# A change to a kernel

A Trainium2 kernel in raw Bass. Each change is traced through the code before it is run; then its result is given, and at the end why.

## The inputs

From the reference program:

~~~python
D_MODEL = 1024
BATCH = 1
SEQ = 256
DEPTH = 1
SB_HEADS = 8
SB_HEAD_DIM = 64
MLA_HEADS = 8
QK_NOPE_DIM = 64
QK_ROPE_DIM = 32
V_HEAD_DIM = 64
Q_LORA_RANK = 256
KV_LORA_RANK = 128
SB_WIDTH = SB_HEADS * SB_HEAD_DIM
MLA_WIDTH = MLA_HEADS * V_HEAD_DIM
D_MIX = SB_WIDTH + MLA_WIDTH
IN_COLS = 3 * SB_WIDTH + Q_LORA_RANK + KV_LORA_RANK + QK_ROPE_DIM
D_FF = 2816
CONV_WIDTH = 3
PLE_DIM = 256
Q_BLOCK = 128
ROPE_THETA = 10000.0
NORM_EPS = 1e-6
MAX_POS_OFFSET = 4096
CHUNK = 64
D_MIX_2 = D_MODEL
C_CONV = D_MIX_2 // 4
CONV_WIDTH_2 = 31
N_HEADS = 8
HEAD_DIM = 64
D_ATT = N_HEADS * HEAD_DIM
D_Q_LAT = 256
D_KV_LAT = 128
IDX_HEADS = 8
IDX_DIM = 64
TOPK_MAX = 256
C_POOL = D_MIX_2 // 4
POOL_WINDOWS = (2, 4, 8, 16)
POOL_GROUP = C_POOL // 4
N_GROUPS = 4
EXPERTS_PER_GROUP = 8
N_EXPERTS = N_GROUPS * EXPERTS_PER_GROUP
D_EXPERT = 512
MOE_BLOCK = 128
EPS = 1e-6
IN_SPLITS = (C_CONV, C_CONV, D_Q_LAT, D_KV_LAT, IDX_HEADS * IDX_DIM, IDX_DIM, IDX_HEADS, C_POOL)
def setup_inputs(seed=0):
    out = dict(first_inputs(seed))
    for name, value in second_inputs(seed + 1).items():
        if name != "x":
            out[name + "_2"] = value
    return out
def setup_inputs(seed=0):
    import zlib
    import numpy as np
    out = dict(_drawn_inputs(seed))
    spreads = {}
    factors = {'conv_b': 6.183,
     'g_ple_gate': 5.526,
     'b_ple_gate': 8.0,
     'norm1_g_2': 8.0,
     'conv_b_2': 52.749,
     'conv_ln_g_2': 8.0,
     'conv_ln_b_2': 50.986,
     'q_norm_g_2': 8.0,
     'kv_norm_g_2': 8.0,
     'w_uq_2': 3.159,
     'w_uk_2': 3.061,
     'pool_scale_2': 5.623,
     'norm2_g_2': 5.33,
     'router_g_b_2': 8.0,
     'router_e_b_2': 8.0}
    for name, (base, spread) in spreads.items():
        noise = np.random.default_rng([zlib.crc32(name.encode()), seed]).standard_normal(out[name].shape)
        drawn = base * np.exp(spread * noise) if base else spread * noise
        out[name] = __import__('jax').numpy.asarray(drawn.astype(out[name].dtype))
    for name, factor in factors.items():
        out[name] = (out[name] * factor).astype(out[name].dtype)
    return out
~~~

## The kernel

This version passes the check below. Parts that the changes do not touch are left out, as marked.

~~~python
import math
import itertools
import concourse.bass as bass
from concourse import mybir
from contextlib import ExitStack
import numpy as np
F32 = mybir.dt.float32
F32R = mybir.dt.float32r
I32 = mybir.dt.int32
ALU = mybir.AluOpType
ACT = mybir.ActivationFunctionType
AX = mybir.AxisListType
S = 256
# ... lines 14 to 16 left out
SLOT = 4096
# ... lines 18 to 32 left out
NCOLS = 0
# ... lines 34 to 36 left out
CONSTS = [("ident", 128), ("ntri", 128), ("ones", 128), ("freq", 1), ("sign", 1), ("rev", 16), ("iota", 32), ("rcount", 512)]
CON = {}
NCON = 0
# ... lines 40 to 48 stand in the diff
POOL_WO = {("lo", 0, 2), ("lo", 1, 5), ("lo", 1, 7)}
POOL_UP = {("lo", 0, k) for k in (0, 1, 2, 3, 5, 7)} | {("lo", j, k) for j in range(1, 11) for k in (3, 7)}
# ... lines 51 to 56 left out
class Issue:
    def __init__(self, ins):
        self.ins = ins
    def then_inc(self, signal, *key):
        signal.value += signal.step
        signal.at[key[0] if len(key) == 1 else key] = signal.value
        if self.ins is not None:
            self.ins.then_inc(signal.sem, signal.step)
        return (signal.sem, signal.value)
class Program:
# ... lines 67 to 69 left out
    def wait_ge(self, *marks):
        for mark in marks:
            if mark is None:
                continue
            sem, value = mark
            if value > self.passed.get(id(sem), 0):
                self.passed[id(sem)] = value
                if self.e is not None:
                    self.e.wait_ge(sem, value)
    def matmul(self, o, l, r, start, stop):
        return Issue(self.e and self.e.matmul(o, l, r, start=start, stop=stop, skip_group_check=True))
    def transpose(self, o, i, ident):
        return Issue(self.e and self.e.transpose(o, i, ident))
    def activation(self, o, i, f, **kw):
        return Issue(self.e and self.e.activation(o, i, f, **kw))
    def copy(self, o, i, scale=1.0):
        return Issue(self.e and self.e.activation(o, i, ACT.Copy, scale=scale))
# ... lines 87 to 90 left out
    def tensor_tensor(self, o, a, b, op):
        return Issue(self.e and self.e.tensor_tensor(o, a, b, op))
# ... lines 93 to 96 left out
    def scalar_tensor_tensor(self, o, a, s, b, op0, op1):
        return Issue(self.e and self.e.scalar_tensor_tensor(out=o, in0=a, scalar=s, in1=b, op0=op0, op1=op1))
    def reciprocal(self, o, i):
        return Issue(self.e and self.e.reciprocal(o, i))
    def memset(self, o, v):
        return Issue(self.e and self.e.memset(o, v))
    def max(self, o, i):
        return Issue(self.e and self.e.max(o, i))
    def match_replace(self, o, m, i, v):
        return Issue(self.e and self.e.match_replace(o, m, i, v))
    def reduce(self, o, i, op):
        return Issue(self.e and self.e.tensor_reduce(o, i, AX.X, op))
# ... lines 109 to 114 stand in the diff
    with ExitStack() as ctx:
        def sb(name, shape, dt=F32):
# ... lines 117 to 119 left out
        with ExitStack() as rounded_ring:
            fr_slots = [rounded_ring.enter_context(nc.sbuf_tensor(f"fr_{i}", [128, SLOT], F32R)) for i in range(RING)]
# ... lines 122 to 124 left out
        g_pre_mix, xT = xg[:, 0:8], xg[:, 8:2056]
# ... lines 126 to 128 left out
        sq = sb("sq", [128, 2048])
# ... lines 130 to 133 left out
        cols = sb("cols", [128, NCOLS])
        con = sb("con", [128, NCON])
# ... lines 136 to 139 left out
        ps = ctx.enter_context(nc.psum_tensor("ps", [128, 8, 512], F32))
# ... lines 141 to 146 left out
        pe_lat, act_lat, dve_lat, pool_lat = signals("lat")
        pe_mod, act_mod, dve_mod, pool_mod = signals("mod")
        pe_soft, act_soft, dve_soft, pool_soft = signals("soft")
        pe_wo, act_wo, dve_wo, pool_wo = signals("wo")
        pe_joint, act_joint, dve_joint, pool_joint = signals("joint")
        pe_up, act_up, dve_up, pool_up = signals("up")
# ... lines 153 to 155 left out
        pe_conv, act_conv, dve_conv, pool_conv = signals("conv")
        pe_out2, act_out2, dve_out2, pool_out2 = signals("out2")
        pe_route, act_route, dve_route, pool_route = signals("route")
        pe_exp, act_exp, dve_exp, pool_exp = signals("exp")
# ... lines 160 to 166 stand in the diff
        over_in = [Signal(sem(f"over_ring{i}"), 16) for i in range(RING)]
        over_stored = Signal(sem("over_stored"), 16)
        def slot(name, j):
            i = PLACE[name, j]
            return ring[:, i * SLOT:(i + 1) * SLOT]
        def loaded(name, j, half=0):
            return ring_in[PLACE[name, j]][name, j, half]
        def col(name, k=0, n=1):
            o = COL[name][0] + k
            return cols[:, o:o + n]
# ... lines 177 to 179 left out
        def tile(buf, k, o=0):
            return buf[:, o + k * S:o + (k + 1) * S]
        def bank(b, lo=0, hi=512):
            return ps[:, b, lo:hi]
# ... lines 184 to 199 left out
        qm, km, vm = 7680, 9728, 11776
        qn, kvn, cosT, sinT, rt = 12800, 13312, 13568, 13824, 14080
        cond, modp, pA, rxo = 15104, 6144, 16384, 17152
# ... lines 203 to 209 left out
        rcol, silu_c, mod, small = misc[:, 4:6], misc[:, 8:16], misc[:, 256:304], misc[:, 16:48]
# ... lines 211 to 230 left out
        partial, fac, mt, dg = misc[:, 56:60], misc[:, 72:78], yT, rb[:, 0, :]
# ... lines 232 to 242 left out
        pT, eT, brow = 0, 512, 2560
# ... lines 244 to 272 left out
        sums = ar[:, 768:1024]
# ... lines 274 to 348 left out
        def tensor(pe):
# ... lines 350 to 356 left out
            def turned_over(b, r):
                for j in range(2):
                    t = pe.matmul(bank(b, 128 * j, 128 * j + 128), r[:, j:j + 1].broadcast_to([128, 128]), ident, True, True)
                return t
# ... lines 361 to 373 stand in the diff
                pe.wait_ge(dve_mod["sum", s], *free)
                for c in range(4):
                    t = pe.matmul(ps[:, 5, 4 * c:4 * c + 4], ar[:, modp + 128 * c:modp + 128 * c + 128], ident[:, 0:128:32], True, True)
                t.then_inc(pe_mod, "total", s)
# ... lines 378 to 383 left out
            for k in range(8):
                pe.wait_ge(landed[("w0", "w1", "w2", "w2", "w4", "w4", "w6", "w6")[k]]["all"], dve_in["h", k])
# ... lines 386 to 389 left out
            pe.wait_ge(landed["con"]["all"])
            column_sums(0, [(tile(sq, k), act_in["sq", k // 4]) for k in range(8)]).then_inc(pe_in, "sums")
            for k in range(8):
# ... lines 393 to 402 left out
                if k == 0:
                    pe.wait_ge(act_in["sums"])
                    pe.matmul(half(0, 1), ones, sd[:, 0, :], True, True).then_inc(pe_in, "total")
# ... lines 406 to 493 left out
            for i in range(4):
                b = 4 + i % 2
                pe.wait_ge(dve_lat["kvn"], *(((act_lat["qm", i], dve_lat["qm", i]) if i < 2 else (act_lat["km", i - 2],))))
                pe.matmul(half(b, 0), slot("wqkv", 0)[:, KVU + 128 * i:KVU + 128 * i + 128], ar[:, kvn:kvn + S],
                          True, True).then_inc(pe_lat, "km", i)
                if i == 1:
                    for p in range(2, 4):
                        pe.wait_ge(pool_stick["w", p], dve_lat["qm", 2], act_lat["qm", 2])
                        weighted(p, pair(wT, p), vS, 7).then_inc(pe_stick, "values", p)
            for j in range(2):
                pe.wait_ge(act_lat["km", 2 + j])
                pe.matmul(bank(4 + j), ar[:, kvn + 128 * j:kvn + 128 * j + 128], slot("wqkv", 0)[:, KVU + 512:KVU + 1024],
                          True, True).then_inc(pe_lat, "vm", j)
# ... lines 507 to 512 left out
            def mla_scores(i):
                pe.wait_ge(act_lat["qm", 3], dve_lat["qm", 3], act_lat["km", 3], pool_lat["kr"],
# ... lines 515 to 519 left out
            def turn(kind, i, sbuf):
# ... lines 521 to 526 left out
                t.then_inc(pe_soft, kind, "turn", i)
            def values(kind, i, pbuf, v, *ready):
                pe.wait_ge(act_soft[kind, "turned", i], *ready)
                weighted(i, pbuf, v, OB[i // 2]).then_inc(pe_soft, kind, "values", i)
# ... lines 531 to 556 stand in the diff
                o = bank(2 * j + n)
                for k in ks:
# ... lines 559 to 567 left out
            for n in range(2):
                for j in range(2):
                    out_products(j, n, range(4))
                    if (j, n) == (0, 0):
                        pe.wait_ge(dve_mod["mod", 0])
                        column_sums(5, [(tile(sq, k), act_wo["osq", k // 2]) for k in range(4)]).then_inc(pe_wo, "sums", 1)
                        pe.wait_ge(act_wo["sums", 1])
                        pe.matmul(half(5, 1), ones, sd[:, 1, :], True, True).then_inc(pe_wo, "total", 1)
# ... lines 576 to 587 stand in the diff
            def token_sums(name, b, *free):
                pe.wait_ge(*free)
                column_sums(b, [(tile(sq, k), act_joint[name, "xsq", k // 2]) for k in range(8)]).then_inc(pe_joint, name, "sums")
            def token_columns(name, b):
                pe.wait_ge(act_joint[name, "sums"])
                for j in range(2):
                    t = pe.matmul(ps[:, b, S + j:S + j + 1], sd[:, 0, 128 * j:128 * j + 128], ones[:, 0:1], True, True)
# ... lines 595 to 604 stand in the diff
            for j in range(11):
                for k in range(8):
                    wh, wl = weight_place(8 * j + k)
                    pe.wait_ge((pool_up if ("lo", j, k) in POOL_UP else dve_up)["lo", j, k])
                    if j == 0:
                        pe.wait_ge(act_up["x_hi", k])
                    for m in range(4):
                        if k == 0 and m % 2 == 0:
                            pe.wait_ge(dve_up["conv", j - 2, m // 2] if j > 1 else
# ... lines 614 to 620 left out
                    if j == 0:
                        pe.wait_ge(dve_up["x_lo", k])
# ... lines 623 to 626 left out
            def down(f, j, n):
# ... lines 628 to 631 left out
                if f == 0:
                    pe.wait_ge(act_joint["mix", "rroot"], dve_up["h", 7], dve_joint["mix", "x", 3])
# ... lines 634 to 645 left out
            def embed(j, n, *free):
                pe.wait_ge(loaded("wple", 0), landed["p"]["all"], *free)
# ... lines 648 to 659 left out
            embed(0, 0, dve_up["conv", 9, 1])
            pe.wait_ge(dve_up["conv", 10, 1])
            to_features("ffn", (0, 1, 2, 3))
# ... lines 663 to 668 stand in the diff
                    gate(j, 0, k)
                if k == 4:
                    token_sums("ffn", 3, dve_joint["ffn", "x", 7])
                    token_columns("ffn", 3)
# ... lines 673 to 692 stand in the diff
                return three_products(o, wh[:, c], wl[:, c], tile(fr, k, HH), tile(fr, k, HL), (0, 2, 1)[p], start, k == 7 and p == 2)
            for k in range(8):
# ... lines 695 to 704 left out
                    t = pe.matmul(o, slot("win2", j)[:, step * k + lo:step * k + lo + n], tile(hT, k), k == 0, k == 7)
                return t
            for j in range(2):
                pe.wait_ge((act_joint["ple", "rroot"], dve_in2["h", 7])[j])
# ... lines 709 to 715 left out
                if j == 0:
                    pe.wait_ge(dve_in2["lo", 2], dve_mod["sum", 2])
# ... lines 718 to 721 left out
            pe.wait_ge(loaded("win2", 2), act_in2["h", 7])
            pe.wait_ge(act_in2["wit"], dve_mod["mod", 2])
# ... lines 724 to 768 left out
                        t = pe.matmul(half(b, n), slot("wsm2", 0)[:, o:o + 128], tile(ar, k, cqn), k == 0, k == 1)
# ... lines 770 to 777 left out
                    t = pe.matmul(half(b, par), slot("wsm2", 0)[:, UK + 128 * h:UK + 128 * h + 128], tile(ar, i, qu), True, True)
# ... lines 779 to 914 left out
            for g in range(GROUPS):
                x0 = 1024 * (g % 2)
# ... lines 917 to 991 left out
        def scalar(act):
# ... lines 993 to 1082 left out
            def shares(kind, i, s, scale):
                m = small[:, (i % 2) * 16:(i % 2) * 16 + 16]
                act.wait_ge(dve_soft[kind, "max", i])
                for par in range(2):
                    for lo, hi, c in ((0, 128, par), (128, 384, 2 + par)):
                        x = s[:, par * 384 + lo:par * 384 + hi]
                        act.activation(x, x, ACT.Exp, bias=m[:, 4 + c:5 + c], scale=scale,
                                       accum_out=m[:, 8 + c:9 + c]).then_inc(act_soft, kind, "exp", i)
# ... lines 1091 to 1116 left out
            scale = 96 ** -0.5
# ... lines 1118 to 1177 left out
            for k in range(8):
                act.wait_ge(dve_up["h", k])
                act.copy(tile(fr, k, XH), tile(yT, k)).then_inc(act_up, "x_hi", k)
            def conv_base(j, p):
                act.wait_ge(pe_up[j, 7], pool_up["f_lo", j - 2] if j > 1 else dve_up["x_lo", 7])
                for i in range(2):
                    f = 2 * j + i + 22 * p
                    act.activation(conv_place(j, p)[:, S * i:S * i + S], half(up_bank(j, p), i), ACT.Identity, scale=col("conv_w", 88 + f),
                                   bias=col("conv_b", f)).then_inc(act_up, "base", j, p, i)
            def conv_step(j, step):
# ... lines 1188 to 1191 left out
                elif step == 5:
                    act.wait_ge(dve_up["conv", j, 0])
# ... lines 1194 to 1197 left out
            for j in range(11):
                for k in range(8):
                    if j or k > 3:
# ... lines 1201 to 1206 stand in the diff
                if i > 1 and i % 2 == 0:
                    conv_step(10, i // 2)
# ... lines 1209 to 1220 left out
            def gate_rounded(n, k):
                src, hi, _ = gate_part(n, k)
                act.wait_ge(loaded("wgate", n), pe_gate[1, 0, k] if n else pe_down[21, 1, 1])
                act.copy(hi, src).then_inc(act_gate, "hi", n, k)
            def gate_input(k):
                act.wait_ge(dve_joint["ffn", "x", k])
                act.copy(tile(fr, k, GX[0]), tile(xT, k), col("g_ple_gate", k)).then_inc(act_gate, "x_hi", k)
# ... lines 1228 to 1390 left out
            for i, (lo, n) in enumerate(END_PARTS):
                for j in range(2):
                    act.wait_ge(pe_end["sum", j, i])
                    act.activation(hT[:, 1024 * j + lo:1024 * j + lo + n], ps[:, YB[2 * j + lo // 512], lo % 512:lo % 512 + n], ACT.Square,
                                   accum_out=part8[:, 8 * j + i:8 * j + i + 1]).then_inc(act_end, "sq", j, i)
# ... lines 1396 to 1402 left out
        def vector(dve):
# ... lines 1404 to 1416 left out
            pf, kk = ar[R2, rt:rt + S], ar[R2, rt + S:rt + 2 * S]
            dve.wait_ge(landed["pos"]["all"])
            t = dve.tensor_copy(pf, pos_i[R2, :]).then_inc(dve_in, "pos")
# ... lines 1420 to 1493 left out
            dve.scalar_tensor_tensor(ar[:, kvn:kvn + S], lat[:, 512:768], col("g_kv_lat"), rb[:, 1, :], ALU.mult, ALU.mult).then_inc(dve_lat, "kvn")
# ... lines 1495 to 1497 left out
            x2 = by(ar[R, o:o + 512], S)
            cb = ar[R, cosT:cosT + S].rearrange("p (o t) -> p o t", o=1).broadcast_to([32, 2, S])
            sb_ = ar[RS, sinT:sinT + S].rearrange("p (o t) -> p o t", o=1).broadcast_to([32, 2, S])
            for i in range(4):
# ... lines 1502 to 1504 left out
                dve.tensor_tensor(x1, by(ps[R, b, :], S), cb, ALU.mult).then_inc(dve_lat, "q_cos", i)
                dve.wait_ge(dve_lat["qm", i - 1] if i else None)
                t = dve.tensor_tensor(x2, by(ps[RS, b, :], S), sb_, ALU.mult).then_inc(dve_lat, "q_sin", i)
                dve.wait_ge(t)
                dve.tensor_tensor(x1, x1, x2, ALU.add).then_inc(dve_lat, "qm", i)
            for j in range(2):
                dve.wait_ge(pe_lat["vm", j])
                dve.tensor_copy(ar[:, vm + 512 * j:vm + 512 * j + 512], bank(4 + j)).then_inc(dve_lat, "vm", j)
            def maxima(kind, i, s, mask, scale):
                m, s2 = small[:, (i % 2) * 16:(i % 2) * 16 + 16], as2(s)
                dve.wait_ge(pe_soft[kind, "scores", i], pe_soft[kind, "turn", i - 2] if i > 1 else None)
# ... lines 1516 to 1520 left out
                dve.tensor_scalar(m[:, 4:8], m[:, 0:4], -scale, None, ALU.mult).then_inc(dve_soft, kind, "max", i)
            def shares(kind, i, s):
# ... lines 1523 to 1526 left out
                for par in range(2):
                    for lo, hi, c in ((0, 128, par), (128, 384, 2 + par)):
# ... lines 1529 to 1540 stand in the diff
                dve.wait_ge(act_wo["hi", n, k])
                dve.tensor_tensor(lo, src, hi.bitcast(F32), ALU.subtract).then_inc(dve_wo, "lo", n, k)
# ... lines 1543 to 1549 left out
            def group_norm(k):
                g = k // 4
                dve.wait_ge(dve_wo["r", g], act_stick["osq", 1] if g == 0 else act_wo["osq", 1])
                dve.scalar_tensor_tensor(tile(hT, k), tile(hT, k), col("g_grp", k), rb[:, g, :], ALU.mult, ALU.mult).then_inc(dve_wo, "norm", k)
            mla_s, mla_mask, scale = (yT[:, 0:768], yT[:, 768:1536]), wide(cm, 2), 96 ** -0.5
            dve.wait_ge(pool_in["cm"], dve_lat["kvn"])
# ... lines 1556 to 1584 left out
            def token_copy(name, j, n, src, *free):
                i = 2 * j + n
                dve.wait_ge(act_joint[name, "sq", j, n], *free)
                dve.tensor_copy(mt[:, 512 * i:512 * i + 512], src).then_inc(dve_joint, name, "mt", j, n)
# ... lines 1589 to 1592 left out
            def token_diagonal(name, j):
                dve.wait_ge(act_joint[name, "root", j])
                t = dve.reciprocal(fac[:, 4 + j:5 + j], fac[:, 2 + j:3 + j]).then_inc(dve_joint, name, "recip", j)
                dve.wait_ge(t)
                dve.tensor_scalar(dg[:, 128 * j:128 * j + 128], ident, fac[:, 4 + j:5 + j], None, ALU.mult).then_inc(dve_joint, name, "dg", j)
# ... lines 1598 to 1604 left out
            def add_turned(name, k, b, gain):
                x = tile(xT, k)
                dve.wait_ge(pe_joint[name, "turn", 0, k // 2], pe_joint[name, "turn", 1, k // 2])
                dve.scalar_tensor_tensor(x, half(b, k % 2), gain, x, ALU.mult, ALU.add).then_inc(dve_joint, name, "x", k)
            def joint_row(name, c):
                dve.wait_ge(act_joint[name, "rroot"])
                dve.reciprocal(misc[:, c + 2:c + 4], misc[:, c:c + 2]).then_inc(dve_joint, name, "rrecip")
# ... lines 1612 to 1614 left out
            joint_row("mix", 116)
            mod_sum(1)
            for k in range(9):
                if k < 8:
                    dve.wait_ge(pe_joint["mix", "over"])
                    dve.scalar_tensor_tensor(tile(yT, k), tile(xT, k), col("g_pre_ffn", k), half(3, 0), ALU.mult, ALU.mult).then_inc(dve_up, "h", k)
                if k:
                    dve.wait_ge(act_up["x_hi", k - 1])
# ... lines 1623 to 1628 stand in the diff
                    y, u = conv_place(j, p)[:, S * i:S * i + S], half(up_bank(j, p), i)
                    dve.wait_ge(act_up["base", j, p, 1] if d == 1 else dve_up["tap", j, p, i])
                    dve.scalar_tensor_tensor(y[:, d:S], u[:, 0:S - d], col("conv_w", 44 * (2 - d) + f), y[:, d:S], ALU.mult, ALU.add).then_inc(
                        dve_up, *(("tap", j, p, i) if d == 1 else ("conv", j, p)))
# ... lines 1633 to 1641 left out
            for j in range(11):
                for k in range(8):
                    if ("lo", j, k) not in POOL_UP:
                        hi, lo = weight_place(8 * j + k)
                        dve.wait_ge(act_up["hi", j, k])
# ... lines 1647 to 1656 stand in the diff
            def gate_input(k):
                hi, lo = (tile(fr, k, o) for o in GX)
                dve.wait_ge(act_gate["x_hi", k])
                dve.scalar_tensor_tensor(lo, tile(xT, k), col("g_ple_gate", k), hi.bitcast(F32), ALU.mult, ALU.subtract).then_inc(dve_gate, "x_lo", k)
            for k in range(8):
                add_turned("ffn", k, k // 2, col("g_post_ffn", k))
# ... lines 1663 to 1665 left out
            for k in range(0, 8, 2):
                if k == 4:
                    joint_row("ffn", 120)
# ... lines 1669 to 1674 stand in the diff
                    y, g = mt[:, 512 * i:512 * i + 512], ar[:, eT + 512 * i:eT + 512 * i + 512]
                    dve.wait_ge(pe_gate[j, n, 7], dve_joint["ffn", "rrecip"], landed["brow"]["all"], pe_joint["ffn", "turn", 1, 3])
                    dve.scalar_tensor_tensor(y, bank(ZB[j, n]), misc[:, 122 + j:123 + j], ar[:, brow + 512 * n:brow + 512 * n + 512],
# ... lines 1678 to 1688 stand in the diff
                dve.tensor_tensor(lo, src, hi.bitcast(F32), ALU.subtract).then_inc(dve_in2, "lo", j, k)
            for k in range(4):
                second_rest(0, k)
            joint_row("ple", 124)
            dve.wait_ge(pool_conv["ut"])
            dve.scalar_tensor_tensor(ut, ident, -1000.0, ut, ALU.mult, ALU.add).then_inc(dve_conv, "ut")
            t = dve.scalar_tensor_tensor(gc1, mod[:, 8:16], 1.0, col("norm1_g", 0, 8), ALU.add, ALU.mult).then_inc(dve_in2, "gain")
            dve.wait_ge(t, pe_joint["ple", "over"])
            for k in range(9):
                if k < 8:
                    dve.scalar_tensor_tensor(tile(hT, k), tile(xT, k), gc1[:, k:k + 1], half(3, 0), ALU.mult, ALU.mult).then_inc(dve_in2, "h", k)
# ... lines 1700 to 1718 left out
            for c in range(2):
                dve.tensor_scalar(acc[c], upad[:, c, 0:S], col("conv_k2", 31 * c), col("conv_b2", c), ALU.mult, ALU.add).then_inc(
# ... lines 1721 to 1856 left out
            t = dve.tensor_tensor(denom, denom, gs, ALU.mult).then_inc(dve_route, "both")
# ... lines 1858 to 1901 left out
        def gpsimd(pool):
# ... lines 1903 to 1910 left out
                return pool.tensor_copy(by(c, 32)[:, :, 0], silu_c).then_inc(pool_mod, "cond", i)
# ... lines 1912 to 1981 left out
            for lo, src, c in ((0, p2, 0), (64, p4, 0), (0, p8, 1), (64, p16, 1)):
                o = CON["rcount"][0] + S * c
                pool.wait_ge(t, landed["rcount"]["all"])
                t = pool.tensor_tensor(ar[lo:lo + 64, pmx + S * c:pmx + S * c + S], ar[lo:lo + 64, src + 16:src + 272],
                                       con[lo:lo + 64, o:o + S], ALU.mult).then_inc(pool_conv, "mean", c)
# ... lines 1987 to 1990 left out
            t = pool.tensor_tensor(rwg.rearrange("p (k n) -> p k n", n=36), rw3,
                                   gc.rearrange("p (k o) -> p k o", o=1).broadcast_to([128, 8, 36]), ALU.mult).then_inc(pool_conv, "rwg")
            for k in range(1, 7):
                pool.wait_ge(t, act_out2["xsq", k], act_out2["xsq", 0])
                t = pool.tensor_tensor(sums, sums, tile(sq, k % 4), ALU.add).then_inc(pool_out2, "squares", k)
# ... lines 1996 to 2000 left out
        def used(name, j, half=1):
            if name == "exps":
                return (pe_exp["slot", j, half] if j % 12 < 8 else pe_exp["slot", j],)
            if name == "wup":
                return (pe_up[j, 7],)
# ... lines 2006 to 2012 stand in the diff
                ("wple", 0): (pe_gate["e", 1, 1],), ("wgate", 0): (pool_gate["lo", 0, 7],),
                ("wgate", 1): (dve_gate["lo", 1, 6], pool_gate["lo", 1, 7]), ("win2", 0): (pe_in2["glu"],), ("win2", 1): (pe_in2["qi", 1],),
                ("win2", 2): (pe_conv["ckv"],), ("win2", 3): (pe_conv["pool"],), ("wsm2", 0): (pe_conv["vd", 1], pool_conv["rw"]),
                ("wout2", 0): (pe_out2["tile", 3],), ("wout2", 1): (pe_out2["tile", 7],)}[name, j]
        def sync(sp):
            for n, o, i in (("x0", xg[:, 0:520], A["xg"][:, 0:520]),
                            ("w0", ring[:, 0:512], A["win"][0][:, 0:512]), ("w1", ring[:, 512:1024], A["win"][0][:, 512:1024]),
                            ("x2", xg[:, 520:1032], A["xg"][:, 520:1032]), ("w2", ring[:, 1024:2048], A["win"][0][:, 1024:2048]),
                            ("x4", xg[:, 1032:2056], A["xg"][:, 1032:2056]), ("w4", ring[:, 2048:3072], A["win"][0][:, 2048:3072]),
                            ("w6", ring[:, 3072:4096], A["win"][0][:, 3072:4096]), ("cols", cols[:, :], A["cols"]),
                            ("con", con[:, 0:rco], A["con"][:, 0:rco]), ("pos", pos_i, A["pos"])):
                sp.dma_start(o, i).then_inc(landed[n], "all")
            def ring_load(name, j):
                n = {("win", 3): 3584, ("wqkv", 0): 3072, ("wdown", 5): 2048, ("wple", 0): 2048, ("win2", 3): 2048,
                     ("wsm2", 0): 3104}.get((name, j), SLOT)
                if name == "exps" and j in (12, 13):
                    for h in range(2):
                        sp.wait_ge(*used(*BEFORE[name, j], h))
# ... lines 2031 to 2037 stand in the diff
                if (name, j) == ("win", 1):
                    n = 2048
                    sp.dma_start(slot(name, j)[:, 0:n], A[name][j][:, 0:n]).then_inc(ring_in[PLACE[name, j]], name, j, 0)
                    sp.dma_start(slot(name, j)[:, n:SLOT], A[name][j][:, n:SLOT]).then_inc(landed["k4"], "all")
                    return
                sp.dma_start(slot(name, j)[:, 0:n], A[name][j][:, 0:n]).then_inc(ring_in[PLACE[name, j]], name, j, 0)
            def more_load(j, name, *free):
                lo = 0
                sp.wait_ge(*free)
                for o in more[j]:
                    n = o.shape[1]
                    sp.dma_start(o, A["exps"][j][:, lo:lo + n]).then_inc(landed[name], "all")
                    lo += n
            for name, j in STREAM[:-1]:
                if (name, j) == ("wple", 0):
                    sp.wait_ge(pe_up[10, 7])
                    sp.dma_start(ar[:, pT:pT + 512], A["pT"]).then_inc(landed["p"], "all")
                    sp.dma_start(ar[:, brow:brow + 1024], A["brow"]).then_inc(landed["brow"], "all")
# ... lines 2056 to 2061 stand in the diff
                    more_load(7, "more7", pe_out2["pool", 1], pe_out2["rbias"], pe_soft["dsa", "values", 3], act_out2["at", 0], act_out2["at", 1],
                              dve_conv["tap", 30, 1], pool_conv["pm"], pool_conv["rwg"], dve_out2["rbias"], act_out2["pool", 1])
# ... lines 2064 to 2069 left out
            sp.wait_ge(*used(*BEFORE["exps", j]))
            for i, (lo, hi) in enumerate(((0, 2048), (2048, 3072), (3072, 4096))):
                o = last_place(3 + i)
                sp.dma_start(ring[:, o:o + hi - lo], A["exps"][j][:, lo:hi]).then_inc(landed[f"last{i}"], "all")
            for j in range(2):
                sp.wait_ge(act_end["out", j], dve_end["out", j])
                sp.dma_start(out[:, 1024 * j:1024 * j + 1024], sq[:, 1024 * j:1024 * j + 1024]).then_inc(stored, "out", j)
# ... lines 2077 to 2090 left out
        def over_sync(sp):
            for ex in range(NE):
                for s in range(12):
                    n = 12 * ex + s
                    sp.wait_ge(over_pe[("slot",) + divmod(n - RING, 12)] if n >= RING else None)
# ... lines 2096 to 2145 left out
        def over_scalar(act):
# ... lines 2147 to 2162 left out
            for j in range(2):
                for n in range(2):
                    act.wait_ge(over_pe["sum", 1, 1], over_dve["clear", j])
                    act.activation(hT[:, 1024 * j + 512 * n:1024 * j + 512 * n + 512], bank(YB[2 * j + n]), ACT.Square,
                                   accum_out=part8[:, 8 * j + n:8 * j + n + 1]).then_inc(over_act, "sq", j, n)
# ... lines 2168 to 2251 left out
def _rows(w):
    k, n = w.shape
    return w.reshape(k // 128, 128, n).transpose(1, 0, 2)
# ... lines 2255 to 2260 left out
def lay_out(I):
    L = {k: np.asarray(v) for k, v in I.items()}
# ... lines 2263 to 2265 left out
    A = {}
# ... lines 2267 to 2308 left out
    qkv = np.zeros((1, 128, SLOT), np.float32)
    qkv[0, :, 0:2048] = _rows(heads).reshape(128, -1)
    qkv[0, :, 2048:3072] = np.concatenate([kv[:, :, 0:64].reshape(128, 512), kv[:, :, 64:128].reshape(128, 512)], 1)
    A["wqkv"] = qkv
    A["wo"] = _slots([L["w_o"][:, 0:512], L["w_o"][:, 512:1024]])
    w = L["w_up"]
    A["wup"] = _slots([np.concatenate([w[:, 256 * i:256 * i + 256], w[:, 2816 + 256 * i:2816 + 256 * i + 256]], 1) for i in range(11)])
# ... lines 2316 to 2323 stand in the diff
    A["win2"] = _slots([w[:, 0:512], w[:, 896:1408], np.concatenate([ki, w[:, 1472:1480], pad, w[:, 512:896]], 1), w[:, 1480:1736]])
    sm = np.zeros((1, 128, SLOT), np.float32)
    sm[0, :, 0:1024] = _rows(L["w_uq_2"].reshape(256, 512)).reshape(128, -1)
    uk = L["w_uk_2"]
    for h in range(8):
        sm[0, 64 * (h % 2):64 * (h % 2) + 64, 1024 + 128 * h:1024 + 128 * h + 128] = uk[:, h, :].T
    sm[0, :, 2048:2560] = L["w_uv_2"].reshape(128, 512)
# ... lines 2331 to 2361 left out
~~~

## The check

Each version is built for the chip and then run in the instruction-level simulator with its race detector on. The run must end, and the outputs must be finite and agree with the reference within bounds. A version can fail by a data race, a semaphore race, a deadlock, NaN or inf, wrong values, a read of memory that it has not written, or a refusal by the build. The simulator fills memory that was never written with NaN and refuses most reads of bytes that still belong to an earlier tile.

## Change 1, to the kernel above

~~~diff
--- before.py
+++ after.py
@@ -40,9 +40,10 @@
 for _n, _c in CONSTS:
     CON[_n] = (NCON, _c)
     NCON += _c
-STREAM = ([("win", 1), ("win", 3), ("win", 2), ("wqkv", 0)] + [("modw", j) for j in range(7)] + [("wo", 0), ("wo", 1), ("wup", 0), ("modw", 7)]
-          + [("wup", j) for j in range(1, 11)] + [("wdown", j) for j in range(6)] + [("wple", 0), ("wgate", 0), ("wgate", 1)]
-          + [("modw", j) for j in range(8, 12)] + [("win2", j) for j in range(4)] + [("wsm2", 0), ("wout2", 0), ("wout2", 1)]
+STREAM = ([("win", 1), ("win", 3), ("win", 2), ("wqkv", 0)] + [("modw", j) for j in range(4, 10)] + [("wo", 0), ("wo", 1)]
+          + [("wup", j) for j in range(7)] + [("modw", 0)] + [("wup", j) for j in range(7, 11)]
+          + [("wdown", 0), ("modw", 1), ("wdown", 1), ("wdown", 2), ("modw", 2), ("wdown", 3), ("modw", 3), ("wdown", 4), ("wdown", 5)]
+          + [("wple", 0), ("wgate", 0), ("modw", 10), ("wgate", 1), ("modw", 11)] + [("win2", j) for j in range(4)] + [("wsm2", 0), ("wout2", 0), ("wout2", 1)]
           + [("exps", j) for j in (0, 1, 2, 4, 5, 10, 11, 12, 13, 14, 15, 16)] + [("exps", j) for j in range(19, 96)])
 PLACE = dict(zip(STREAM, itertools.chain((1, 2, 3, 4, 5), itertools.cycle((0, 1, 2, 3, 6, 4, 5)))))
 BEFORE = {x: y for i, x in enumerate(STREAM) for y in [z for z in STREAM[:i] if PLACE[z] == PLACE[x]][-1:]}
@@ -109,6 +110,9 @@
     def affine_select(self, o, base, pattern, multiplier, fill):
         return Issue(self.e and self.e.affine_select(out=o, in_=o, pattern=pattern, base=base, channel_multiplier=multiplier,
                                                      compare_op=ALU.is_ge, fill=fill))
+    def products_sum(self, o, a, b, total):
+        return Issue(self.e and self.e.tensor_tensor_reduce(out=o, in0=a, in1=b, scale=1.0, scalar=0.0, op0=ALU.mult, op1=ALU.add,
+                                                            accum_out=total))
     def dma_start(self, o, i):
         return Issue(self.e and self.e.dma_start(o, i))
 def build(nc, A, out):
@@ -160,7 +164,7 @@
         pe_end, act_end, dve_end, pool_end = signals("end")
         ring_in = [Signal(sem(f"ring{i}_in"), 16) for i in range(RING)]
         landed = {n: Signal(sem(f"{n}_in"), 16) for n in (
-            ["x0", "x2", "x4", "w0", "w1", "w2", "w4", "w6", "cols", "con", "rcount", "k4", "pos", "p", "brow"]
+            ["x0", "x2", "x4", "w0", "w1", "w2", "w4", "w6", "cols", "con", "rcount", "k4", "pos", "p", "brow", "crow"]
             + ["more3", "more6", "more7", "more8", "more9", "again17", "again18", "last0", "last1", "last2"])}
         stored = Signal(sem("stored"), 16)
         over_pe, over_act, over_dve = (Signal(sem(f"over_{e}")) for e in ("pe", "act", "dve"))
@@ -361,13 +365,14 @@
             def mod_half(j, kk, *free):
                 mod_slot(j, *free, parts=(kk,))
             def mod_slot(j, *free, parts=(0, 1)):
-                b = 4 if j // 4 else 5
-                pe.wait_ge(loaded("modw", j), pool_mod["cond", j // 8], *free)
+                b = 4 if j > 7 else 5
+                pe.wait_ge(loaded("modw", j), pool_mod["cond", j // 10], *free)
                 for kk in parts:
                     k = 2 * (j % 4) + kk
                     for q in range(4):
                         t = pe.matmul(ps[32 * q:32 * q + 32, b, :], ar[:, cond + 32 * k:cond + 32 * k + 32],
-                                      slot("modw", j)[:, 2048 * kk + 512 * q:2048 * kk + 512 * q + 512], k == 0, k == 7)
+                                      slot("modw", j)[:, 2048 * kk + 512 * q:2048 * kk + 512 * q + 512],
+                                      (j, kk) in ((4, 0), (8, 0), (10, 0)), (j, kk) in ((7, 1), (9, 1), (11, 1)))
                 if kk:
                     t.then_inc(pe_mod, "slot", j)
             def mod_total(s, *free):
@@ -531,26 +536,25 @@
             mla_s, mla_p = (yT[:, 0:768], yT[:, 768:1536]), (ar[:, pA:pA + 768], sq[:, 1280:2048])
             mla_scores(0)
             mla_scores(1)
-            mod_slot(0, dve_lat["vm", 1])
-            mod_slot(1)
+            mod_slot(4, dve_lat["vm", 1])
+            mod_slot(5)
             pe.wait_ge(act_stick["o", 1])
             column_sums(7, [(tile(ar, k), act_stick["osq", k // 2]) for k in range(4)]).then_inc(pe_wo, "sums", 0)
             turn("mla", 0, mla_s[0])
-            mod_slot(2)
+            mod_slot(6)
             mla_scores(2)
             turn("mla", 1, mla_s[1])
-            mod_slot(3)
+            mod_slot(7)
             pe.wait_ge(act_wo["sums", 0])
             pe.matmul(half(7, 1), ones, sd[:, 0, :], True, True).then_inc(pe_wo, "total", 0)
             mla_scores(3)
             values("mla", 0, mla_p[0], vm, dve_lat["vm", 1], dve_lat["qm", 3])
             values("mla", 1, mla_p[1], vm)
-            mod_slot(4, dve_lat["vm", 0])
+            mod_slot(8, dve_lat["vm", 0])
             turn("mla", 2, mla_s[0])
-            mod_slot(5)
+            mod_slot(9)
             turn("mla", 3, mla_s[1])
             values("mla", 2, mla_p[0], vm, act_wo["root", 0])
-            mod_half(6, 0)
             values("mla", 3, mla_p[1], vm)
             mod_total(0)
             def out_products(j, n, ks):
@@ -576,12 +580,12 @@
             for n in range(2):
                 for j in range(2):
                     out_products(j, n, range(4, 8))
-            def to_features(name, TB, tokens=(0, 1)):
+            def to_features(name, TB, tokens=(0, 1), apart=False):
                 for j in tokens:
                     pe.wait_ge(dve_joint[name, "dg", j], dve_joint[name, "mt", j, 1])
                     for k in range(8):
-                        o = (k % 2) * S + 128 * j
-                        t = pe.matmul(bank(TB[k // 2], o, o + 128), mt[:, 1024 * j + 128 * k:1024 * j + 128 * k + 128],
+                        b, o = ((2 + k // 2, 128 * (k % 2)) if j else (k // 4, 128 * k % 512)) if apart else (k // 2, (k % 2) * S + 128 * j)
+                        t = pe.matmul(bank(TB[b], o, o + 128), mt[:, 1024 * j + 128 * k:1024 * j + 128 * k + 128],
                                       dg[:, 128 * j:128 * j + 128], True, True)
                         if k % 2:
                             t.then_inc(pe_joint, name, "turn", j, k // 2)
@@ -595,10 +599,8 @@
                 t.then_inc(pe_joint, name, "cols")
             pe.wait_ge(act_wo["o", 1])
             to_features("mix", (6, 7, 0, 1))
-            mod_slot(7)
             token_sums("mix", 2, dve_joint["mix", "mt", 1, 0])
             token_columns("mix", 2)
-            mod_half(6, 1)
             pe.wait_ge(dve_joint["mix", "rrecip"])
             turned_over(3, misc[:, 118:120]).then_inc(pe_joint, "mix", "over")
             mod_total(1, act_wo["root", 1])
@@ -663,6 +665,7 @@
             embed(1, 0, dve_joint["ffn", "mt", 1, 0])
             embed(0, 1, act_gate["e", 0, 0])
             embed(1, 1, act_gate["e", 1, 0])
+            mod_half(10, 0, dve_up["conv", 9, 1])
             pe.wait_ge(act_gate["e", 1, 1], dve_joint["ffn", "mt", 1, 1])
             for k in range(8):
                 for j in range(2):
@@ -673,20 +676,16 @@
             for j in range(2):
                 for k in range(8):
                     gate(j, 1, k)
-            mod_slot(8)
             pe.wait_ge(act_joint["ffn", "rroot"], dve_gate["z", 0, 0], dve_gate["z", 1, 0])
-            to_features("ple", (2, 3, 6, 7), (0,))
-            mod_half(9, 0)
-            to_features("ple", (2, 3, 6, 7), (1,))
-            mod_half(9, 1)
-            mod_half(10, 0)
+            to_features("ple", (2, 3, 6, 7, 0, 1), (0,), apart=True)
+            mod_half(10, 1)
+            to_features("ple", (2, 3, 6, 7, 0, 1), (1,), apart=True)
+            mod_half(11, 0)
             token_sums("ple", 2, dve_joint["ple", "x", 1])
-            mod_half(10, 1)
             token_columns("ple", 2)
-            mod_half(11, 0)
+            mod_half(11, 1)
             pe.wait_ge(dve_joint["ple", "rrecip"], dve_joint["ple", "x", 3])
             turned_over(3, misc[:, 126:128]).then_inc(pe_joint, "ple", "over")
-            mod_half(11, 1)
             pe.wait_ge(loaded("win2", 0), dve_gate["z", 0, 1], dve_gate["z", 1, 1])
             def second_products(o, j, k, c, p, start):
                 _, wh, wl = second_part(j, k)
@@ -1201,6 +1200,9 @@
                         up_rounded(j, k)
                     if j:
                         conv_step(j - 1, k)
+                if j == 0:
+                    act.wait_ge(landed["crow"]["all"])
+                    act.activation(sq[:, 0:1024], sq[:, 0:1024], ACT.Silu).then_inc(act_mod, "crow")
             for i, (f, n) in enumerate(DOWN_ORDER):
                 act.wait_ge(loaded("wdown", f // 4), pe_up[10, 4 + i] if i < 4 else pe_down[DOWN_ORDER[i - 4]])
                 weight_rounded(i, down_src(f, n), act_down, "hi", f, n)
@@ -1529,12 +1531,14 @@
                         x = s[:, par * 384 + lo:par * 384 + hi]
                         dve.tensor_scalar(x, x, m[:, 12 + c:13 + c], None, ALU.mult).then_inc(dve_soft, kind, "shares", i)
             def mod_sum(s):
-                dve.wait_ge(pe_mod["slot", 4 * s + 2], pe_mod["slot", 4 * s + 3], pe_mod["total", s - 1] if s else None)
+                j = (6, 8, 10)[s]
+                dve.wait_ge(pe_mod["slot", j], pe_mod["slot", j + 1], pe_mod["total", s - 1] if s else None)
                 dve.tensor_copy(ar[:, modp:modp + 512], bank(4 if s else 5)).then_inc(dve_mod, "sum", s)
             def mod_total(s):
                 turned = ps[:, 5, 0:16].rearrange("p (c q) -> p q c", q=4)
-                o, mb = (x.rearrange("p (q c) -> p q c", c=4) for x in (mod[:, 16 * s:16 * s + 16], col("mod_b", 16 * s, 16)))
-                dve.wait_ge(pe_mod["total", s])
+                o = (mod[:, 32:48] if s else mod[:, 16:32]).rearrange("p (q c) -> p q c", c=4)
+                mb = o if s == 2 else col("mod_b", 16 * s + 16, 16).rearrange("p (q c) -> p q c", c=4)
+                dve.wait_ge(pe_mod["total", s], dve_mod["mod", 1] if s == 2 else None)
                 dve.tensor_tensor(o, turned, mb, ALU.add).then_inc(dve_mod, "mod", s)
             def out_rest(n, k):
                 src, hi, lo = wo_part(n, k)
@@ -1623,6 +1627,16 @@
                     dve.tensor_tensor(tile(fr, k - 1, XL), tile(yT, k - 1), tile(fr, k - 1, XH).bitcast(F32), ALU.subtract).then_inc(
                         dve_up, "x_lo", k - 1)
             mod_total(1)
+            def mod_column(i):
+                j, o = i // 4, 1024 * (i % 4)
+                dve.wait_ge(loaded("modw", j), act_mod["crow"])
+                if i > 0:
+                    dve.wait_ge(dve_mod["column", i - 1])
+                t = dve.products_sum(sq[:, 1024:2048], slot("modw", j)[:, o:o + 1024], sq[:, 0:1024], mod[:, i:i + 1]).then_inc(dve_mod, "column", i)
+                if i == 15:
+                    dve.wait_ge(t)
+                    dve.tensor_tensor(mod[:, 0:16], mod[:, 0:16], col("mod_b", 0, 16), ALU.add).then_inc(dve_mod, "first")
+            DOWN_COLUMNS = range(7, 41, 3)
             def conv_tap(j, p, d):
                 for i in range(2):
                     f = 2 * j + i + 22 * p
@@ -1647,10 +1661,14 @@
                         dve.tensor_tensor(lo, slot("wup", j)[:, 512 * k:512 * k + 512], hi.bitcast(F32), ALU.subtract).then_inc(dve_up, "lo", j, k)
                     if j:
                         conv_step(j - 1, k)
+                    if j > 6 and k == 1:
+                        mod_column(j - 7)
             for i, (f, n) in enumerate(DOWN_ORDER):
                 hi, lo = weight_place(i)
                 dve.wait_ge(act_down["hi", f, n])
                 dve.tensor_tensor(lo, down_src(f, n), hi.bitcast(F32), ALU.subtract).then_inc(dve_down, "lo", f, n)
+                if i in DOWN_COLUMNS:
+                    mod_column(4 + DOWN_COLUMNS.index(i))
                 if i > 3 and i % 2 == 0:
                     conv_step(10, i // 2)
             tokens_leave("ffn", DB, pool_up["f_lo", 10])
@@ -1669,6 +1687,12 @@
                 src, hi, lo = gate_part(1, k)
                 dve.wait_ge(act_gate["hi", 1, k])
                 dve.tensor_tensor(lo, src, hi.bitcast(F32), ALU.subtract).then_inc(dve_gate, "lo", 1, k)
+            def add_turned_tokens(j, k):
+                x = tile(xT, k)[:, 128 * j:128 * j + 128]
+                b, o = ((6, 7, 0, 1)[k // 2], 128 * (k % 2)) if j else ((2, 3)[k // 4], 128 * (k % 4))
+                dve.wait_ge(pe_joint["ple", "turn", j, k // 2 if j else k // 2 | 1])
+                dve.scalar_tensor_tensor(x, bank(b, o, o + 128), col("g_post_ple", k), x, ALU.mult, ALU.add).then_inc(
+                    dve_joint, "ple", *(("x", k) if j else ("first", k)))
             for n in range(2):
                 for j in range(2):
                     i = 2 * j + n
@@ -1678,11 +1702,16 @@
                                              ALU.mult, ALU.add).then_inc(dve_gate, "z", j, n)
                     dve.wait_ge(act_gate["s", j, n], act_gate["e", j, n])
                     dve.tensor_tensor(y, y, g, ALU.mult).then_inc(dve_joint, "ple", "mt", j, n)
+                    if n and j:
+                        for k in range(4):
+                            add_turned_tokens(0, k)
                     if n:
                         token_total("ple", j)
                         token_diagonal("ple", j)
+            for k in range(4, 8):
+                add_turned_tokens(0, k)
             for k in range(8):
-                add_turned("ple", k, (2, 3, 6, 7)[k // 2], col("g_post_ple", k))
+                add_turned_tokens(1, k)
             def second_rest(j, k):
                 src, hi, lo = second_part(j, k)
                 dve.wait_ge(act_in2["hi", j, k])
@@ -2006,7 +2035,7 @@
             if name == "wdown":
                 return (pe_down[4 * j + 3, 1] if j < 5 else pe_down[21, 1, 1],)
             if name == "modw":
-                return (pe_mod["slot", j],)
+                return (dve_mod["column", 4 * j + 3] if j < 4 else pe_mod["slot", j],)
             return {
                 ("win", 1): (pe_in["k", 7, 2],), ("win", 3): (pe_lat["lat", 7],), ("win", 2): (pe_lat["v7", 1],), ("wqkv", 0): (pe_lat["vm", 1],),
                 ("wo", 0): (dve_wo["lo", 0, 7], pool_wo["lo", 0, 2]), ("wo", 1): (dve_wo["lo", 1, 6], pool_wo["lo", 1, 7]),
@@ -2031,7 +2060,7 @@
                         sp.dma_start(slot(name, j)[:, 2048 * h:2048 * h + 2048],
                                      A[name][j][:, 2048 * h:2048 * h + 2048]).then_inc(ring_in[PLACE[name, j]], name, j, h)
                     return
-                if (name, j) == ("modw", 1):
+                if (name, j) == ("modw", 5):
                     sp.wait_ge(pe_in["q", 7])
                 elif (name, j) in BEFORE:
                     sp.wait_ge(*used(*BEFORE[name, j]))
@@ -2056,6 +2085,9 @@
                 ring_load(name, j)
                 if (name, j) == ("wqkv", 0):
                     sp.dma_start(con[:, rco:rco + 512], A["con"][:, rco:rco + 512]).then_inc(landed["rcount"], "all")
+                if (name, j) == ("wup", 2):
+                    sp.wait_ge(pe_joint["mix", "sums"])
+                    sp.dma_start(sq[:, 0:1024], A["crow"]).then_inc(landed["crow"], "all")
                 if (name, j) == ("exps", 4):
                     more_load(3, "more3", pe_conv["qu", 1], dve_in2["glu"])
                 elif (name, j) == ("exps", 5):
@@ -2316,8 +2348,10 @@
     A["wdown"] = _slots([L["w_down"][512 * i:512 * i + 512] for i in range(6)])
     A["wple"] = _slots([L["w_ple"]])
     A["wgate"] = _slots([L["w_ple_gate"][:, 0:512], L["w_ple_gate"][:, 512:1024]])
-    A["modw"] = np.stack([_rows(L["mod_w_2"][256 * t:256 * t + 256, 2048 * i:2048 * i + 2048]).reshape(128, SLOT)
-                          for i in range(3) for t in range(4)])
+    A["crow"] = np.broadcast_to(L["c_2"][0].reshape(1, 1024), (128, 1024))
+    w = L["mod_w_2"]
+    A["modw"] = np.stack([w[:, 512 * t:512 * t + 512].reshape(1024, 4, 128).transpose(2, 1, 0).reshape(128, SLOT) for t in range(4)]
+                         + [_rows(w[256 * t:256 * t + 256, 2048 * i:2048 * i + 2048]).reshape(128, SLOT) for i in range(1, 3) for t in range(4)])
     w = L["w_in_2"]
     ki = w[:, 1408:1472]
     pad = np.zeros((1024, 56), np.float32)
~~~

### Trace

1. Hunks in order.
- STREAM: `modw` is reordered; PLACE and BEFORE follow.
- `products_sum`: a new VectorE instruction.
- `landed` gains "crow".
- `mod_slot`: bank 4 if j > 7 else 5, cond index `j // 10`, new start and stop pairs.
- PE attention part: slots 4 to 9 replace 0 to 5, and half 6 goes.
- `to_features` gains `apart`; slots 7 and 6 leave the mix part.
- PE gate part: `mod_half(10, 0, ...)` comes before the gates; 10 and 11 interleave with "ple"; banks 0 and 1 are added.
- ACT: Silu on `sq[:, 0:1024]`.
- DVE: `mod_sum`, `mod_total`, `mod_column`, `add_turned_tokens`.
- `used`, `ring_load`, the crow DMA, and the layouts of `crow` and `modw`.

2. Places by hand. Win and wqkv keep 1 to 4, and modw4 takes 5. Then modw5 to 9 take 0, 1, 2, 3, 6; wo0 takes 4, wo1 5. wup0 to 6 take 0, 1, 2, 3, 6, 4, 5; modw0 takes 0; wup7 to 10 take 1, 2, 3, 6. wdown0 takes 4, modw1 5, wdown1 0, wdown2 1, modw2 2, wdown3 3, modw3 6, wdown4 4, wdown5 5. wple takes 0, wgate0 1, modw10 2, wgate1 3, modw11 6, win2 0 takes 4. The entry count before win2 is 38 in both versions, so every later place is unchanged. modw5 is the first stream tenant of place 0 and has the special wait `pe_in["q", 7]`.

3. Does the SP order lock? modw0 waits for `pe_up[0, 7]`, wdown1 for column 3, which DVE issues at j = 10, k = 1. Column 3 needs modw0 and crow only. modw3 needs `pe_up[10, 7]`. wdown5 needs column 7, issued at i = 7 + 3·3 = 16, and column 7 needs modw1, already loaded. modw10 needs column 11 (i = 28), modw11 column 15 (i = 40). The weights of those steps precede these loads in the stream. `range(7, 41, 3)` has 12 members, 7 to 40, giving columns 4 to 15. No cycle among these.

4. Crow. SP waits for `pe_joint["mix", "sums"]`, so the reads of all eight `sq` tiles are over before `sq[:, 0:1024]` is overwritten. ACT waits for the landing, applies Silu after j = 0, and increments `act_mod`. Each column waits for it and for its `modw` load. The sink `sq[:, 1024:2048]` is rewritten 16 times, each after `dve_mod["column", i - 1]`. Could the "ffn" squares arrive too early? The last rests come at i above 40, behind `dve.wait_ge(t)` of column 15. Whether `conv_place` touches `sq` is in left-out lines.

5. Values. The layout puts column 512t + 128q + p at partition p, offset 1024q + k. `mod_column(i)` reads t = i // 4, q = i % 4, against silu(c) along k, so `mod[p, i]` is the dot product for column 128i + p. The bias for 0:16 follows `dve.wait_ge(t)`. Both tensor inputs are in SBUF starting at partition 0, with an equal count of 1024; `accum_out` is [128, 1]. The Trainium skill does not give this builder's signature.

6. Matmul modulation. Slots 4 to 7 give k = 0 to 7 in bank 5 and go to `mod[:, 16:32]`. Slots 8 and 9 give k = 0 to 3, slots 10 and 11 k = 4 to 7, both for `mod[:, 32:48]`. Each group starts at (4,0), (8,0) or (10,0). The four q outputs lie in four quadrants, and the Trainium skill's PSUM page says `first_mm` clears only the bank times quadrants written, so they are independent. Total 1 adds `mod_b` 32:48; total 2 uses `mb = o` after `dve_mod["mod", 1]`. The halves add up once with one bias.

7. Early half 10 leaves bank 4 open across the gates. Who else uses bank 4? Down's first wait names bank 2 and 3 readers and "mix" x 3 (banks 6, 7), which points to down in 2, 3, 6, 7 and up in 0, 1, 4, 5. embed(0, ·) waits for conv 9, so it is in 4 or 5; embed(1, ·) waits for an "ffn" copy. The gates wait for e(1, 1) and mt(1, 1), fitting 6 and 7, then x 7, fitting 0 and 1. Bank 4 would conflict only if embed(0, ·) sits there; the left-out lines of `embed` decide that, and the new explicit wait on conv 9, 1 is what bank 4 as an up bank needs.

8. Cond 1 is now needed before the gates. Its pool position and its waits are left out; a position behind rests of gate half 1 would lock, since those rests wait for `pe_gate[1, 0, k]`. Nothing printed places it there. Slots 8 and 9 now read cond 0; whether pool's rewrite is ordered after them is also unprinted.

9. "ple" features. Token 0: k 0 to 3 in bank 2, k 4 to 7 in bank 3, at 128·(k % 4). DVE reads `((2, 3)[k // 4], 128 * (k % 4))` after turn 1 or 3, so a bank's four writes are finished. Token 1: 6, 7, 0, 1, two each; DVE's tuple matches, after its own turn. Banks 6 and 7 are free by z(0,0) and z(1,0). Banks 0 and 1 hold z(·, 1), but token 1 waits for dg 1, issued after mt(1, 1), itself after z(1, 1).

10. Can DVE lock, adding token 0 before dg 1? Token 0's features need dg 0 and mt(0, 1), both earlier. PE then stops at dg 1 only in token 1, after half (10, 1). modw10 is already due by column 11. No cycle.

11. Do second products overwrite banks 0 and 1 before token 1 is read? Their printed wait names only the load of `win2` 0 and the z marks. However PE first waits for `dve_joint["ple", "rrecip"]`, on the same signal and later than "x", 7. That closes it. Bank 2's reuse waits for x 1, after all the "first" marks; bank 3's reuse likewise.

12. xT is updated earlier than before. The gate inputs read it before `pe_gate[1, 1, 7]`, which DVE awaits in z(1, 1); the "ffn" squares are covered by `rrecip`. The squares of "ple" wait for "x", which now follows both halves.

13. Removed waits: slot 4 carries vm 1 for bank 5, and slot 8 carries vm 0 for bank 4. wo0 in place 4 waits for `pe_lat["vm", 1]`. `gc1` reads `mod[:, 8:16]` long after "first", with DVE waits on later PE work between; ScalarE/VectorE queues are strict FIFO by the Trainium skill's PSUM page.

14. Forecast: no printed line yields a fault. The riskiest new access is token 1's features in banks 0 and 1 before second products; the `rrecip` wait closes it. Residual doubt lies in the unprinted bank of embed(0, ·), the place of cond 1, and other users of `sq`. A pass is expected.

Verdict before the run: it passes the check (chance of passing: 73 in 100).

### Result

The version passed the check.

## Why change 1 passed

A near version failed with a data race:

~~~text
PsumBankConflict: PSUM bank conflict (core 0): DVE READ(ps) and the earlier PE WRITE(ps) both use PSUM bank 2, partitions 0-31, and nothing orders them: the earlier instruction is PE instruction #2073 and engine DVE is only synchronized with PE instructions through #2071.
Prior Instruction I-3628 :  PE Matmult out=[dt.float32@ps_set+1408:[[4096, 128], [1, 128]]] in=[dt.float32@rb_set:[[512, 128], [1, 128]], dt.float32@yT_set+384:[[2048, 128], [1, 128]]] start_tensor_calc=True stop_tensor_calc=True tile_size=(128, 128) tile_position=(0, 0)  update:S[pe_joint]++1
[cut]
~~~

From that version to this one:

~~~diff
--- before.py
+++ after.py
@@ -585,5 +585,5 @@
                     pe.wait_ge(dve_joint[name, "dg", j], dve_joint[name, "mt", j, 1])
                     for k in range(8):
-                        b, o = (2 * j + k // 4, 128 * (k % 4)) if apart else (k // 2, (k % 2) * S + 128 * j)
+                        b, o = ((2 + k // 2, 128 * (k % 2)) if j else (k // 4, 128 * k % 512)) if apart else (k // 2, (k % 2) * S + 128 * j)
                         t = pe.matmul(bank(TB[b], o, o + 128), mt[:, 1024 * j + 128 * k:1024 * j + 128 * k + 128],
                                       dg[:, 128 * j:128 * j + 128], True, True)
@@ -678,7 +678,7 @@
                     gate(j, 1, k)
             pe.wait_ge(act_joint["ffn", "rroot"], dve_gate["z", 0, 0], dve_gate["z", 1, 0])
-            to_features("ple", (2, 3, 6, 7), (0,), apart=True)
+            to_features("ple", (2, 3, 6, 7, 0, 1), (0,), apart=True)
             mod_half(10, 1)
-            to_features("ple", (2, 3, 6, 7), (1,), apart=True)
+            to_features("ple", (2, 3, 6, 7, 0, 1), (1,), apart=True)
             mod_half(11, 0)
             token_sums("ple", 2, dve_joint["ple", "x", 1])
@@ -1689,7 +1689,8 @@
                 dve.tensor_tensor(lo, src, hi.bitcast(F32), ALU.subtract).then_inc(dve_gate, "lo", 1, k)
             def add_turned_tokens(j, k):
-                x, o = tile(xT, k)[:, 128 * j:128 * j + 128], 128 * (k % 4)
-                dve.wait_ge(pe_joint["ple", "turn", j, k // 2])
-                dve.scalar_tensor_tensor(x, bank((2, 3, 6, 7)[2 * j + k // 4], o, o + 128), col("g_post_ple", k), x, ALU.mult, ALU.add).then_inc(
+                x = tile(xT, k)[:, 128 * j:128 * j + 128]
+                b, o = ((6, 7, 0, 1)[k // 2], 128 * (k % 2)) if j else ((2, 3)[k // 4], 128 * (k % 4))
+                dve.wait_ge(pe_joint["ple", "turn", j, k // 2 if j else k // 2 | 1])
+                dve.scalar_tensor_tensor(x, bank(b, o, o + 128), col("g_post_ple", k), x, ALU.mult, ALU.add).then_inc(
                     dve_joint, "ple", *(("x", k) if j else ("first", k)))
             for n in range(2):
~~~

The place most likely to break is the DVE read of "ple" products from a PSUM bank that PE is still filling. Token 0 puts k 0 to 3 in bank 2 and k 4 to 7 in bank 3, while `to_features` increments after every second k. `dve.wait_ge(pe_joint["ple", "turn", j, k // 2 if j else k // 2 | 1])` makes token 0 wait for turn 1 or turn 3, the last write of the bank. Token 1 has only two products in each of banks 6, 7, 0 and 1, so turn `k // 2` ends its bank.

The near version waited for `k // 2` with four products per bank. Its message names a PE write at `ps_set+1408`, which is 2·512 + 384: bank 2, k = 3, matching `yT_set+384`. DVE was synchronized through #2071, two instructions before #2073, hence k = 1 and turn 0. The reader is likely the add for k 0 or 1. Its columns are disjoint from the write, but the bank is the same. The message enforces that rule, and the Trainium skill's PSUM page states it: two engines on one bank and quadrant at once collide, even at different addresses. The near version's token 1 packed banks 6 and 7 in the same way; that pair was not run to a message.

The trace in hindsight. Step 9 decided it: the wait for turn 1 or 3 means "a bank's four writes are finished", which is exactly what the near version lacked.

Step 4 is false in "rewritten 16 times, each after `dve_mod["column", i - 1]`": `if i > 0` gives that wait to 15 of the 16 writes. Column 0 relies on `act_mod["crow"]`, which follows the mix sums.

Step 3's claim that the weights precede the loads rests on the left-out `DOWN_ORDER`. Step 7's banks for embed, up and down are inferred, and step 9's z banks rest on the left-out `ZB`. Step 8 leaves cond open; step 12 assumes the left-out "xsq" wait. The pass settles these doubts, and step 5's about the builder, for the check only; the chip was not run.

To carry over. When a change packs more matmul outputs into one PSUM bank, or lets another engine read them in smaller pieces, check that each read is ordered against every write to the same bank and quadrant and not only against the write of its own columns.
